# A change to a kernel

A Trainium2 kernel in raw Bass. Each change is traced through the code before it is run; then its result is given, and at the end why.

## The inputs

From the reference program:

~~~python
D_MODEL = 1024
BATCH = 1
SEQ = 256
DEPTH = 2
N_MIXERS = 2
N_A = (DEPTH + N_MIXERS - 1) // N_MIXERS
N_B = DEPTH // N_MIXERS
RWKV_HEAD = 64
RWKV_HEADS = D_MODEL // RWKV_HEAD
D_DECAY_LORA = max(32, int(round(1.8 * D_MODEL ** 0.5 / 32)) * 32)
D_AAA_LORA = max(32, int(round(1.8 * D_MODEL ** 0.5 / 32)) * 32)
D_MV_LORA = max(32, int(round(1.3 * D_MODEL ** 0.5 / 32)) * 32)
D_GATE_LORA = max(32, int(round(0.6 * D_MODEL ** 0.8 / 32)) * 32)
GN_EPS = RWKV_HEAD * 1e-5
ATT_HEADS = 16
ATT_HEAD_DIM = D_MODEL // ATT_HEADS
KV_LATENT = 128
IDX_HEADS = 8
IDX_DIM = 64
TOPK_MAX = 256
TOPK_DIV = 4
Q_BLOCK = 128
DSA_PROJ = ATT_HEADS * ATT_HEAD_DIM + KV_LATENT + IDX_HEADS * IDX_DIM + IDX_DIM + IDX_HEADS
REL_BUCKETS = 32
REL_MAX_DIST = 128
FFN_HIDDEN = -(-8 * D_MODEL // (3 * 256)) * 256
DEEPNORM_ALPHA = (2 * DEPTH) ** 0.25
DEEPNORM_BETA = (8 * DEPTH) ** -0.25
LN_EPS = 1e-5
DEPTH_2 = 4
N_MIXERS_2 = 3
N_FOX_LAYERS = (DEPTH_2 + 2) // 3
def setup_inputs(seed=0):
    out = dict(first_inputs(seed))
    for name, value in second_inputs(seed + 1).items():
        if name != "x":
            out[name + "_2"] = value
    return out
def setup_inputs(seed=0):
    import zlib
    import numpy as np
    out = dict(_drawn_inputs(seed))
    spreads = {}
    factors = {'rwkv_w1': 5.678,
     'rwkv_w2': 6.048,
     'rwkv_a1': 2.706,
     'rwkv_a2': 2.688,
     'rwkv_k_k': 5.525,
     'rwkv_k_a': 3.451,
     'rwkv_lnx_g': 4.338,
     'rwkv_lnx_b': 4.184,
     'dsa_kv_norm': 6.44,
     'fox_q_gain_2': 8.0,
     'fox_k_gain_2': 8.0,
     'gla_o_gain_2': 4.555,
     'gdn_o_gain_2': 5.702}
    for name, (base, spread) in spreads.items():
        noise = np.random.default_rng([zlib.crc32(name.encode()), seed]).standard_normal(out[name].shape)
        drawn = base * np.exp(spread * noise) if base else spread * noise
        out[name] = jnp.asarray(drawn.astype(out[name].dtype))
    for name, factor in factors.items():
        out[name] = (out[name] * factor).astype(out[name].dtype)
    return out
~~~

## The kernel

This version passes the check below. Parts that the changes do not touch are left out, as marked.

~~~python
from contextlib import ExitStack, contextmanager
import numpy as np
import concourse.bass as bass
from concourse import mybir
F32 = mybir.dt.float32
F32R = mybir.dt.float32r
U32 = mybir.dt.uint32
ALU = mybir.AluOpType
ACT = mybir.ActivationFunctionType
AX_X = mybir.AxisListType.X
P = 128
T = 256
NT = T // P
D = 1024
KD = D // P
COLS = 512
# ... lines 17 to 58 left out
class Core:
# ... lines 60 to 82 left out
        self.ps = ctx.enter_context(nc.psum_tensor("ps", [P, 8, COLS], F32))
# ... lines 84 to 109 left out
        hi = self.hth_at if at_hi is None else at_hi
# ... lines 111 to 115 left out
    def plan(self, name, w, blocks, direct=False):
        ktot = w.shape[0] // P
        job = []
# ... lines 119 to 130 left out
        self.jobs.setdefault(name, []).extend(job)
# ... lines 132 to 158 left out
    def split_lo(self, dve, hi, lo, c):
# ... lines 160 to 163 left out
        self.nc.vector.tensor_tensor(lo[:, s, 0:c["nk"], 0:c["width"]], self.raw[:, c["slot"], 0:c["nk"], 0:c["width"]],
                                     hi[:, s, 0:c["nk"], 0:c["width"]].bitcast(F32), ALU.subtract).then_inc(self.lo_done, 1)
    def keep_warm(self, n, bank=3, moving=None):
# ... lines 167 to 169 left out
    def products(self, c, j, t, hi, lo, xh, xl, out, start, stop):
        nc, s, w, k, tok = self.nc, c["idx"] % NSPL, c["width"], c["k0"] + j, slice(t * P, t * P + P)
        nc.tensor.matmul(out(t)[:, 0:w], xh[:, k, tok], hi[:, s, j, 0:w], start=start, stop=False)
        nc.tensor.matmul(out(t)[:, 0:w], xh[:, k, tok], lo[:, s, j, 0:w], start=False, stop=False)
        return nc.tensor.matmul(out(t)[:, 0:w], xl[:, k, tok], hi[:, s, j, 0:w], start=False, stop=stop)
    def mm_block(self, pe, blk, hi, lo, xh, xl, out, ready=None, stop=True, between=None):
        for i, c in enumerate(blk):
            pe.wait_ge(self.lo_done, c["idx"] + 1)
            for t in range(NT):
                if ready is not None:
                    ready(t, c["k0"] + c["nk"])
                for j in range(c["nk"]):
                    r = self.products(c, j, t, hi, lo, xh, xl, out, c is blk[0] and j == 0,
                                      stop and c is blk[-1] and j == c["nk"] - 1)
            r.then_inc(self.used, 1)
            if between is not None:
                between(i)
    def mm_tiles(self, pe, blk, hi, lo, xh, xl, out, tail, tile0=None, ready=None, between=None):
        head, tail = blk[:len(blk) - tail], blk[len(blk) - tail:]
        self.mm_block(pe, head, hi, lo, xh, xl, out, ready, stop=False)
        for t in range(NT):
            for i, c in enumerate(tail):
# ... lines 192 to 195 left out
                for j in range(c["nk"]):
                    end = c is tail[-1] and j == c["nk"] - 1
                    r = self.products(c, j, t, hi, lo, xh, xl, out, not head and i == 0 and j == 0, end)
# ... lines 199 to 202 left out
                    if between is not None:
                        between(t, i, j)
# ... lines 205 to 208 left out
        def sem(what):
            if what not in sems:
                sems[what] = nc.alloc_semaphore(f"{name}_{what}", num=self.numbers.pop(0))
            return sems[what]
# ... lines 213 to 221 left out
        self.eng, self.sem, self.n = eng, sem, 0
# ... lines 223 to 233 left out
class Ada:
    def __init__(self, core, at, items, sums, turn, turn_at=0):
        self.core, self.items = core, items
        self.sums = core.ps[:, sums, :]
        self.turned = core.ps[:, turn, turn_at:turn_at + 4 * len(items)]
        self.part = [core.place("ada_part", [P, COLS], at + 2048 * i) for i in range(min(2, len(items)))]
    def pe_sums(self, pe, sem, n):
        core = self.core
# ... lines 242 to 244 left out
        for c in core.mod[l, b]:
            pe.wait_ge(core.wsem[c["slot"]], core.landed(c))
            for j in range(c["nk"]):
                k = c["k0"] + j
                r = core.nc.tensor.matmul(self.sums[32 * j:32 * j + 32, :], core.condz[:, k, :],
                                          core.raw[:, c["slot"], j, :], start=(k < KG), stop=(k >= KG))
            r.then_inc(core.direct, 1)
    def pe_turn(self, pe, sem, n):
        core = self.core
        pe.wait_ge(sem("ada_part"), n + 1)
        for j in range(COLS // P):
            r = core.nc.tensor.matmul(self.turned[:, 4 * n + j:4 * n + j + 1], self.part[n % 2][:, j * P:j * P + P],
                                      core.c("ones")[:, 0:1], start=True, stop=True)
        r.then_inc(sem("ada_turn"), 1)
    def act_part(self, act, sem, n):
        core = self.core
# ... lines 261 to 264 left out
        core.nc.scalar.copy(self.part[n % 2][:, :], self.sums).then_inc(sem("ada_part"), 1)
    def dve_cols(self, dve, sem):
        core, nb = self.core, COLS // P
# ... lines 268 to 270 left out
        while n < len(self.items):
# ... lines 272 to 276 left out
            core.nc.vector.scalar_tensor_tensor(core.modc[:, l, nb * b:nb * b + w], self.turned[:, nb * n:nb * n + w], one(b),
# ... lines 278 to 283 left out
    nc, a, ps = core.nc, core.a, core.ps
# ... lines 285 to 362 left out
class Splits:
    def __init__(self, core, names, ahead=None):
        self.core = core
        self.hi, self.lo = core.split_rings()
        self.chunks = [c for name in names for blk in core.jobs[name] for c in blk]
        taken = core.ahead.pop(names[0], 0)
        if taken:
            self.hi, self.lo = core.rings
        core.rings = self.hi, self.lo
# ... lines 372 to 384 left out
    def dve(self, dve, n):
        while self.done["dve"] < min(n, len(self.chunks)):
            self.core.split_lo(dve, self.hi, self.lo, self.chunks[self.done["dve"]])
# ... lines 388 to 390 left out
class Turned:
    def __init__(self, core, split, src):
        self.core, self.split, self.src = core, split, src
        self.hi, self.lo = core.act_pair()
    def pe(self, pe, sem):
        nc, ps = self.core.nc, self.core.ps
# ... lines 397 to 409 left out
    def dve(self, dve, sem):
        for b in range(KD // 2):
# ... lines 412 to 415 left out
            self.core.nc.vector.tensor_tensor(self.lo[:, two, :], halves(self.core.ps[:, 4 + b, :]), self.hi[:, two, :].bitcast(F32),
# ... lines 417 to 419 left out
    def between(self, pe, sem):
        return None
class Out:
    def __init__(self, core, tag, split, name, src, base=0, gate=None, tmp=None):
        self.core, self.tag, self.split, self.src, self.base, self.gate, self.tmp = core, tag, split, src, base, gate, tmp
        self.job = core.jobs[name]
        self.e0, self.e1 = split.last(self.job[0]), split.last(self.job[1])
    def s(self, sem, what):
        return sem(f"{self.tag}_{what}")
    def bank(self, n, t):
        return 2 * ((self.base + n) % 2) + t
    def pe(self, pe, sem, between=None):
        core, s, y = self.core, self.split, self.src
        y.pe(pe, sem)
        core.mm_block(pe, self.job[0], s.hi, s.lo, y.hi, y.lo, lambda t: core.ps[:, self.bank(0, t), :], y.ready(pe, sem), between=y.between(pe, sem))
# ... lines 435 to 441 left out
        core.mm_tiles(pe, self.job[1], s.hi, s.lo, y.hi, y.lo, lambda t: core.ps[:, self.bank(1, t), :], 2, self.s(sem, "tile0"), None, between)
# ... lines 443 to 450 left out
    def dve(self, dve, sem):
        self.src.dve(dve, sem)
        self.split.dve(dve, self.e0 + 3)
        dve.wait_ge(self.core.used, self.job[0][-1]["idx"] + 1)
# ... lines 455 to 458 left out
        core, nc = self.core, self.core.nc
# ... lines 460 to 467 left out
    def tile(self, dve, sem, t):
        if t == 0:
            dve.wait_ge(self.s(sem, "tile0"), 1)
        else:
            dve.wait_ge(self.core.used, self.job[1][-1]["idx"] + 1)
        self.residual(dve, sem, 1, t)
class Norm:
    def __init__(self, core, tag, out, name, at):
        self.core, self.tag, self.out, self.job, self.split = core, tag, out, core.jobs[name], out.split
        self.hi, self.lo = core.act_pair()
        self.first = out.split.first(self.job[0])
        st = core.place("nstat", [P, 64], at)
# ... lines 480 to 490 left out
    def turn(self, pe, sem, src, t):
        core, nc, ps = self.core, self.core.nc, self.core.ps
        for h in range(2):
            for j in range(4):
                k = 4 * h + j
                r = nc.tensor.transpose(ps[:, 4 + 2 * t + h, j * P:j * P + P], src[:, t, k * P:k * P + P], core.c("ident"))
            r.then_inc(self.s(sem, "turn"), 1)
    def block(self, pe, sem, between):
        core, s = self.core, self.split
        core.mm_tiles(pe, self.job[0], s.hi, s.lo, self.hi, self.lo, lambda t: core.ps[:, self.out.bank(0, t), :], 2, None,
                      lambda t, k: pe.wait_ge(self.s(sem, "xlo"), 2 * t + k // 4), between)
    def bank(self, t, h, j):
        return self.core.ps[:, 4 + 2 * t + h, j * P:j * P + P]
    def scaled_high(self, act, sem, scale, t, h):
        act.wait_ge(self.s(sem, "turn"), 2 * t + h + 1)
# ... lines 506 to 509 left out
    def scaled_low(self, dve, sem, scale, t, h):
        dve.wait_ge(self.s(sem, "xhi"), 2 * t + h + 1)
        for j in range(4):
            k, tok = 4 * h + j, slice(t * P, t * P + P)
            r = self.core.nc.vector.scalar_tensor_tensor(self.lo[:, k, tok], self.bank(t, h, j), scale[:, k:k + 1], self.hi[:, k, tok].bitcast(F32),
# ... lines 515 to 529 left out
    def squares(self, act, sem):
        for t in range(NT):
            act.wait_ge(self.xdone(sem), NT + t + 1)
            self.core.nc.scalar.activation(self.dump[:, t, :], self.core.x[:, t, :], ACT.Square, accum_out=self.ss[:, t:t + 1]).then_inc(self.s(sem, "ss"), 1)
# ... lines 534 to 582 left out
class LnRms(Norm):
    def __init__(self, core, tag, out, name, ln, scale, at, after):
        super().__init__(core, tag, out, name, at + 8192)
        self.ln, self.scale, self.after = ln, scale, after
# ... lines 587 to 593 left out
    def pe(self, pe, sem):
        def between(t, i, j):
# ... lines 596 to 602 left out
        self.block(pe, sem, between)
    def act(self, act, sem):
# ... lines 605 to 609 left out
        for t in range(NT):
            self.core.nc.scalar.activation(self.dump[:, t, :], self.core.x[:, t, :], ACT.Square, accum_out=self.ss[:, t:t + 1]).then_inc(self.s(sem, "ss"), 1)
# ... lines 612 to 638 left out
class Ln(Norm):
    def __init__(self, core, tag, out, name, ln, mod, at, after=None):
        super().__init__(core, tag, out, name, at + 16384)
        self.ln, self.mod, self.after = ln, mod, after
# ... lines 643 to 651 left out
    def pe(self, pe, sem):
        def between(t, i, j):
# ... lines 654 to 660 left out
        self.block(pe, sem, between)
    def high(self, act, sem, t, h):
        nc, tok, four = self.core.nc, slice(t * P, t * P + P), slice(4 * h, 4 * h + 4)
        act.wait_ge(self.s(sem, "turn"), 2 * t + h + 1)
# ... lines 665 to 670 left out
    def low(self, dve, sem, t, h):
        tok, four = slice(t * P, t * P + P), slice(4 * h, 4 * h + 4)
        dve.wait_ge(self.s(sem, "xhi"), 2 * t + h + 1)
        self.core.nc.vector.tensor_tensor(self.lo[:, four, tok], self.full[:, four, tok], self.hi[:, four, tok].bitcast(F32),
# ... lines 675 to 690 left out
        nc, core = self.core.nc, self.core
# ... lines 692 to 709 left out
        nc, core = self.core.nc, self.core
# ... lines 711 to 723 left out
class Rest:
    def __init__(self, core, norm, dst, side, scaled, silu=None):
        self.core, self.norm, self.dst, self.side, self.scaled, self.silu = core, norm, dst, side, scaled, silu
        self.split, self.job = norm.split, norm.job
    def run(self, who, n, eng, sem):
        if (who, n) in self.side:
            self.side[who, n](eng, sem)
    def bank(self, n, t):
        return self.norm.out.bank(n, t)
    def pe(self, pe, sem):
        core, s, x = self.core, self.split, self.norm
        x.pe(pe, sem)
        self.run("pe", 0, pe, sem)
# ... lines 737 to 743 stand in the diff
        if self.scaled:
            act.wait_ge(self.norm.s(sem, "rms"), 1)
        at = 0
        for n, blk in enumerate(self.job):
            w = blk[0]["width"]
            plain = w if self.silu is None else max(0, min(w, self.silu - at))
            self.split.act(act, self.split.last(blk) + NSPL)
            act.wait_ge(self.core.used, blk[-1]["idx"] + 1)
            for t in range(NT):
                scale = self.norm.rs[:, t:t + 1] if self.scaled else 1.0
# ... lines 754 to 759 left out
            self.run("act", n, act, sem)
            at += w
    def dve(self, dve, sem):
        self.norm.dve(dve, sem)
        for n, blk in enumerate(self.job):
            self.split.dve(dve, self.split.last(blk) + NSPL)
            self.run("dve", n, dve, sem)
    def pool(self, pool, sem):
        self.norm.pool(pool, sem)
        self.run("pool", 0, pool, sem)
class Gated:
    def __init__(self, core, norm, gh, gl, at):
        self.core, self.norm, self.hi, self.lo = core, norm, gh, gl
        self.split, self.job, self.nb = norm.split, norm.job, len(norm.job)
        self.act_s = core.place("ffn_s", [P, 2, NT, T], at)
        self.h_s = core.place("ffn_h", [P, 2, NT, T], at + 4096)
    def bank(self, n, t):
        return self.core.ps[:, self.norm.out.bank(n, t), :]
    def turn(self, pe, sem, n):
        pe.wait_ge(sem("h"), NT * (n + 1))
        if n >= 2:
            pe.wait_ge(sem("glo"), n - 1)
        for j in range(2):
            for t in range(NT):
                r = self.core.nc.tensor.transpose(self.core.ps[:, 4 + n % 2, j * T + t * P:j * T + t * P + P],
                                                  self.h_s[:, n % 2, t, j * P:j * P + P], self.core.c("ident"))
        r.then_inc(sem("hturn"), 1)
    def pe(self, pe, sem):
        core, s, x = self.core, self.split, self.norm
        x.pe(pe, sem)
        for n in range(1, self.nb):
            if n >= 2:
                pe.wait_ge(sem("h"), NT * (n - 1))
            core.mm_block(pe, self.job[n], s.hi, s.lo, x.hi, x.lo, lambda t: self.bank(n, t))
            self.turn(pe, sem, n - 1)
        pe.wait_ge(sem("h"), NT * (self.nb - 1))
    def between(self, pe, sem):
# ... lines 797 to 799 left out
    def act(self, act, sem):
        nc, at = self.core.nc, self.split.first(self.job[0])
# ... lines 802 to 804 left out
        self.norm.act(act, sem)
        for n in range(self.nb):
            self.split.act(act, at + 2 * n + 4)
            act.wait_ge(self.core.used, self.job[n][-1]["idx"] + 1)
# ... lines 809 to 816 left out
    def dve(self, dve, sem):
        nc, at = self.core.nc, self.split.first(self.job[0])
        def low(n):
            dve.wait_ge(sem("ghi"), n + 1)
            nc.vector.tensor_tensor(self.lo[:, 2 * n:2 * n + 2, :], halves(self.core.ps[:, 4 + n % 2, :]),
                                    self.hi[:, 2 * n:2 * n + 2, :].bitcast(F32), ALU.subtract).then_inc(sem("glo"), 1)
        self.norm.dve(dve, sem)
# ... lines 824 to 838 left out
class Tiles:
    def __init__(self, core, src, banks):
        self.core, self.src, self.banks = core, src, banks
        self.hi, self.lo = core.act_pair()
    def turn(self, pe, sem, t):
        core, nc, ps = self.core, self.core.nc, self.core.ps
        for h in range(2):
            for j in range(4):
                k = 4 * h + j
                r = nc.tensor.transpose(ps[:, self.banks[t] + h, j * P:j * P + P], self.src[:, t, k * P:k * P + P], core.c("ident"))
            r.then_inc(sem("y_turn"), 1)
    def four(self, x, t, h):
        return x[:, 4 * h:4 * h + 4, t * P:t * P + P]
    def bank(self, t, h):
        return self.core.ps[:, self.banks[t] + h, :].rearrange("p (k t) -> p k t", t=P)
# ... lines 854 to 856 left out
    def low(self, dve, sem, t, h):
        dve.wait_ge(sem("y_hi"), 2 * t + h + 1)
        self.core.nc.vector.tensor_tensor(self.four(self.lo, t, h), self.bank(t, h), self.four(self.hi, t, h).bitcast(F32),
                                          ALU.subtract).then_inc(sem("y_lo"), 1)
class OutTiles(Out):
    def __init__(self, core, split, name, y):
        super().__init__(core, "y", split, name, y)
        self.list = [c for blk in self.job for c in blk]
    def bank(self, n, t):
        return 2 * (1 - t) + n % 2
    def part(self, pe, sem, m, t):
        core, s, c, y = self.core, self.split, self.list[m], self.src
# ... lines 869 to 871 left out
        for j in range(KG):
            r = core.products(c, j, t, s.hi, s.lo, y.hi, y.lo, lambda t: core.ps[:, self.bank(m // 2, t), :],
# ... lines 874 to 878 left out
    def pe(self, pe, sem, between=None):
# ... lines 880 to 898 left out
def stage_seam(core, before, name, scale, at, dst, side, silu=None, ahead=None):
# ... lines 900 to 906 left out
    body = Rest(core, Rms(core, "m", out, name, scale, at), dst, side, True, silu)
    with core.stage(f"{prev}_{name}") as (block, sem):
        @block.sync
        def _(sp):
            core.issue(sp, out.job[-1][-1]["g"] + 1)
            sp.wait_ge(sem("y_turn"), 4)
            body.run("sync", 0, sp, sem)
            core.issue(sp, body.job[-1][-1]["g"] + 1 + NRAW)
# ... lines 915 to 934 left out
def stage_ffn(core, l, before, name, dst, side, scale=None, at=None, silu=None, ahead=None, bias=None):
# ... lines 936 to 944 left out
    back = Out(core, "z", split, f"ffn_out{l}", Gated(core, ln, gh, gl, gy), 1, (l, GT2), tmp)
    if scale is None:
        norm = Ln(core, "n", back, name, (l, 1), (l + 1, SH1, SC1), lead, ln)
    else:
        norm = LnRms(core, "n", back, name, (l, 1), scale, at, ln)
    body = Rest(core, norm, dst, side, scale is not None, silu)
    with core.stage(f"{prev}_{name}") as (block, sem):
        @block.sync
        def _(sp):
            core.issue(sp, out.job[-1][-1]["g"] + 1)
            sp.wait_ge(sem("y_turn"), KD // 2)
            ln.sync(sp, sem)
            core.issue(sp, back.job[0][0]["g"] + 1)
            norm.sync(sp, sem)
            core.issue(sp, body.job[0][0]["g"] + 1 + NRAW)
            sp.wait_ge(core.used, back.job[-1][-1]["idx"] + 1)
            if bias is not None:
                BiasTable(core).fetch(sp, sem, bias)
            body.run("sync", 0, sp, sem)
            core.issue(sp, body.job[-1][-1]["g"] + 1 + NRAW)
# ... lines 965 to 979 left out
def stage_last(core, before):
# ... lines 981 to 983 left out
    core.at_end = True
    with core.stage("last") as (block, sem):
        @block.sync
        def _(sp):
            dst = core.a["out"].rearrange("a (i p) d -> p (a i) d", p=P)
            core.issue(sp, out.job[-1][-1]["g"] + 1)
# ... lines 990 to 1020 left out
def stage_rwkv_in(core, m, h, dx, xs, low_w):
    nc, a, ps = core.nc, core.a, core.ps
    w1, a1, g1 = low_w
    job = [blk for n in "rkv" for blk in core.jobs[f"rwkv_{n}"]]
    chunks = [c for blk in job for c in blk]
    per = len(chunks) // 3
    used = lambda n: chunks[n]["idx"] + 1
    hi, lo = core.split_rings()
    xh, xl = core.act_pair()
    part = [slice(q * KG, q * KG + KG) for q in range(2)]
    with core.stage("rwkv_in") as (block, sem):
# ... lines 1032 to 1056 left out
        def _(pe):
            core.keep_warm(12, 3, core.x[:, 0, 0:COLS])
            for n, blk in enumerate(job):
# ... lines 1060 to 1062 left out
                core.mm_block(pe, blk, hi, lo, xh, xl, lambda t: ps[:, 2 * (n % 2) + t, :], ready)
# ... lines 1064 to 1077 left out
        def _(dve):
# ... lines 1079 to 1091 left out
            steps(lambda c: core.split_lo(dve, hi, lo, c), lambda n: None, operand, mixed)
            mixed(3)
def stage_rwkv_lora(core, m, w, h, dx, xs, low_w, at, items):
    nc, a, ps = core.nc, core.a, core.ps
    w1, a1, g1 = low_w
    kk, rows, st = w["kk"], w["rows"], w["st"]
# ... lines 1098 to 1202 left out
def stage_rwkv_prepare(core, m, w, items):
    nc, a, ps = core.nc, core.a, core.ps
# ... lines 1205 to 1208 left out
    with core.stage("rwkv_prepare") as (block, sem):
# ... lines 1210 to 1213 left out
        def _(pe):
# ... lines 1215 to 1220 left out
            pe.wait_ge(sem("exps"), 2)
# ... lines 1222 to 1225 left out
            pe.wait_ge(sem("exps"), 3)
# ... lines 1227 to 1230 left out
        def _(act):
            act.wait_ge(sem("cum"), 2)
            for t in range(NT):
# ... lines 1234 to 1236 left out
                nc.scalar.activation(ep[:, t, :], c_in, ACT.Exp).then_inc(sem("exps"), 1)
                nc.scalar.activation(en[:, t, :], c_in, ACT.Exp, scale=-1.0).then_inc(sem("exps"), 1)
                nc.scalar.activation(ex[:, t, :], c_ex, ACT.Exp).then_inc(sem("exps"), 1)
# ... lines 1240 to 1248 left out
        def _(dve):
# ... lines 1250 to 1253 left out
            for t in range(NT):
                dve.wait_ge(sem("exps"), 3 * t + 3)
# ... lines 1256 to 1261 left out
class MidMemory:
    def __init__(self, core, m, w):
# ... lines 1264 to 1266 left out
        self.turned = core.place("turned", [P, 2 * NT, KD, 2, P], at)
# ... lines 1268 to 1280 left out
def stage_rwkv_mid(core, m, w, items):
    nc, ps = core.nc, core.ps
    mm = MidMemory(core, m, w)
    gram, turned, kgram, low, up, state = mm.gram, mm.turned, mm.kgram, mm.low, mm.up, mm.state
# ... lines 1285 to 1295 left out
    half = lambda r_: slice(r_ * COLS, r_ * COLS + COLS)
# ... lines 1297 to 1299 left out
    with core.stage("rwkv_mid") as (block, sem):
# ... lines 1301 to 1308 left out
        def _(pe):
# ... lines 1310 to 1318 left out
            def turn(u):
                t, p = units[u]
                if u >= 2:
                    pe.wait_ge(sem("turned"), u - 1)
                for i, src in enumerate((w["kk"], m.r, m.a, m.k)):
                    r = nc.tensor.transpose(ps[:, u % 2, i * P:i * P + P], src[:, t, p * P:p * P + P], core.c("ident"))
                r.then_inc(sem("turn"), 1)
            def grams(u, i, done):
                t, p = units[u]
                for x in range(2):
                    ch = slice(64 * x, 64 * x + 64)
                    r = nc.tensor.matmul(ps[:, pair_bank(u) + x, i * T:i * T + T], turned[ch, 2 + t, p, i, :],
                                         turned[ch, 1 - t, p, :, :].rearrange("p a t -> p (a t)"), start=True, stop=True)
                r.then_inc(sem(done), 1)
            def b_grams(u):
                pe.wait_ge(sem("turned"), u + 1)
# ... lines 1335 to 1476 left out
        def _(act):
# ... lines 1478 to 1499 left out
            def square(q):
# ... lines 1501 to 1504 left out
                nc.scalar.activation(mm.square[:, r_, :], Y[:, t, half(r_)], ACT.Square).then_inc(sem("square"), 1)
            for u, (t, p) in enumerate(units):
                act.wait_ge(sem("turn"), u + 1)
                nc.scalar.copy(turned[:, slots(t), p, :, :].rearrange("p i a t -> p i (a t)"),
                               ps[:, u % 2, :].rearrange("p (i t) -> p i t", i=2)).then_inc(sem("turned"), 1)
# ... lines 1510 to 1573 left out
        def _(dve):
# ... lines 1575 to 1616 left out
            def y(q):
# ... lines 1618 to 1621 left out
                v.tensor_tensor(Y[:, t, half(r_)], Y[:, t, half(r_)], ps[:, r_, :], ALU.add).then_inc(sem("y"), 1)
# ... lines 1623 to 1629 left out
            def right(r_):
                dve.wait_ge(sem("rhs_mm"), r_ + 1)
                v.tensor_tensor(rhs[1][:, half(r_)], rhs[1][:, half(r_)], ps[:, r_, :], ALU.add).then_inc(sem("rhs"), 1)
# ... lines 1633 to 1644 left out
            def gated(q):
# ... lines 1646 to 1653 left out
                v.tensor_tensor(out, out, gl[:, t, half(r_)], ALU.mult).then_inc(sem("out"), 1)
                dve.wait_ge(sem("out"), 3 * q + 2)
                v.tensor_tensor(out, out, bvg[:, t, half(r_)], ALU.add).then_inc(sem("out"), 1)
# ... lines 1657 to 1724 left out
class BiasTable:
    def __init__(self, core):
        self.core = core
# ... lines 1728 to 1737 left out
    def store(self, pool, sem):
        a, gpsimd = self.core.a, self.core.nc.gpsimd
        pool.wait_ge(sem("u"), 1)
        gpsimd.dma_start(a["bias_row"], self.u).then_inc(sem("row"), 16)
        pool.wait_ge(sem("row"), 16)
# ... lines 1743 to 1746 left out
def stage_dsa_prepare(core, w, items):
    nc, a, ps = core.nc, core.a, core.ps
    proj, st, ckv, kdup = w["proj"], w["st"], w["ckv"], w["kdup"]
# ... lines 1750 to 1752 left out
    with core.stage("dsa_prepare") as (block, sem):
# ... lines 1754 to 1776 left out
                r.then_inc(sem("turn"), 1)
# ... lines 1778 to 1780 left out
        def _(act):
            for t in range(NT):
                nc.scalar.activation(ckv[:, t, :], proj[:, t, c_kv:c_kv + LAT], ACT.Square, accum_out=st[:, t:t + 1]).then_inc(sem("ss"), 1)
# ... lines 1784 to 1787 left out
                act.wait_ge(sem("turn"), b + 1)
# ... lines 1789 to 1815 left out
    nc, ps = core.nc, core.ps
# ... lines 1817 to 1883 left out
def stage_dsa_attend(core, w, items):
    nc, ps = core.nc, core.ps
# ... lines 1886 to 1888 left out
    with core.stage("dsa_attend") as (block, sem):
# ... lines 1890 to 1927 left out
                r.then_inc(sem("turn"), 1)
# ... lines 1929 to 1945 left out
        def _(dve):
            def top(n):
# ... lines 1948 to 1952 left out
                    dve.wait_ge(sem("turn"), n - 1)
                for j in range(4):
                    nc.vector.tensor_tensor_reduce(out=lg[:, n % 2, j, 0:nk],
                                                   in0=ps[:, 2 * (n % 2) + j // 2, (j % 2) * T:(j % 2) * T + nk],
                                                   in1=bm[:, n % 2, j, 0:nk], scale=1.0, scalar=-3.0e38,
                                                   op0=ALU.add, op1=ALU.max, accum_out=mx[:, 4 * n + j:4 * n + j + 1]).then_inc(sem("max"), 1)
# ... lines 1959 to 1973 left out
                dve.wait_ge(sem("turn"), n + 1)
# ... lines 1975 to 1984 left out
        def _(act):
            def exps(n):
                t, g = units[n]
                nk = P * (t + 1)
                act.wait_ge(sem("nmax"), n + 1)
                for j in range(4):
                    nc.scalar.activation(lg[:, n % 2, j, 0:nk], lg[:, n % 2, j, 0:nk], ACT.Exp,
                                         bias=mx[:, 32 + 4 * n + j:33 + 4 * n + j],
                                         accum_out=sm[:, 4 * n + j:4 * n + j + 1]).then_inc(sem("exp"), 1)
            exps(0)
            for n in range(len(units)):
                if n + 1 < len(units):
                    exps(n + 1)
# ... lines 1998 to 2037 left out
def fox_sides(core, w, i):
    nc, a, ps = core.nc, core.a, core.ps
    st, sq, gains, fb, lf, tmp = w["st"], w["sq"], w["gains"], w["fb"], w["lf"], w["tmp"]
# ... lines 2041 to 2043 left out
    side = {}
    def on(eng, n):
        def add(fn):
            side[eng, n] = fn
# ... lines 2048 to 2093 left out
    def squares(s):
        def fn(act, sem):
# ... lines 2096 to 2102 left out
            nc.scalar.activation(sq[:, :, :], qk[s], ACT.Square).then_inc(sem("sq"), 1)
        return fn
    def sums(s):
        def fn(dve, sem):
            dve.wait_ge(sem("sq"), s + 1)
            nc.vector.reduce_sum(st[:, 16 * s:16 * s + 16], by_head(sq), axis=AX_X).then_inc(sem("sums"), 1)
            dve.wait_ge(sem("sums"), s + 1)
# ... lines 2110 to 2125 left out
    def norm(s):
        def fn(dve, sem):
# ... lines 2128 to 2130 left out
            nc.vector.tensor_tensor(x, x, bc_in(rn, P), ALU.mult).then_inc(sem("norm"), 1)
        return fn
    def turn(s):
        def fn(pe, sem):
            pe.wait_ge(sem("norm"), s + 1)
            pe.wait_ge(sem("gains"), 2)
            if s:
                pe.wait_ge(sem("qk_out"), KD // 2)
            for b in range(KD // 2):
                for j in range(2):
                    for t in range(NT):
                        k = 2 * b + j
                        r = nc.tensor.transpose(ps[:, 4 + b, j * T + t * P:j * T + t * P + P], qk[s][:, t, k * P:k * P + P], core.c("ident"))
                r.then_inc(sem("qk_turn"), 1)
        return fn
    def turned(s):
# ... lines 2147 to 2154 left out
    for s in range(2):
        side["act", 2 + 2 * s] = squares(s)
        side["dve", 3 + 2 * s] = sums(s)
        side["dve", 4 + 2 * s] = norm(s)
        side["pe", 5 + 2 * s] = turn(s)
        side["act", 5 + 2 * s] = turned(s)
    return side
class FoxMix(Mixer):
    def __init__(self, core, w):
        self.core, self.w = core, w
        self.y = Tiles(core, w["o"], (0, 4))
        self.units = [(t, g) for t in range(NT) for g in range(2)]
    def bank(self, n):
        return (0, 1, 2, 0)[n]
# ... lines 2169 to 2180 left out
    def turn(self, pe, sem, n):
        core, t = self.core, self.units[n][0]
        pe.wait_ge(sem("exp"), 4 * (n + 1))
        if n >= 2:
            pe.wait_ge(sem("pt"), n)
        for b in range(t + 1):
            for j in range(4):
                bank = 4 + n if t == 0 else 4 + b
                r = core.nc.tensor.transpose(core.ps[:, bank, j * P:j * P + P], self.w["lg"][:, n, j, b * P:b * P + P], core.c("ident"))
        r.then_inc(sem("turn"), 1)
# ... lines 2191 to 2222 left out
    def act(self, act, sem, split):
# ... lines 2224 to 2226 left out
        for n, (t, g) in enumerate(self.units):
            act.wait_ge(sem("nmax"), n + 1)
            for j in range(4):
                nk = P * (t + 1)
                nc.scalar.activation(lg[:, n, j, 0:nk], lg[:, n, j, 0:nk], ACT.Exp, bias=mx[:, 16 + 4 * n + j:17 + 4 * n + j],
                                     accum_out=sm[:, 4 * n + j:4 * n + j + 1]).then_inc(sem("exp"), 1)
# ... lines 2233 to 2239 left out
        eng.wait_ge(sem("turn"), n + 1)
        if n >= 2:
            eng.wait_ge(sem("o_mm"), n - 1)
        bank = 4 + n if t == 0 else 4
        copy(pt[:, n % 2, 0:t + 1, :, :].rearrange("p b h t -> p b (h t)"), self.core.ps[:, bank:bank + 1 + t, :]).then_inc(sem("pt"), 1)
    def dve(self, dve, sem, split):
        nc, w = self.core.nc, self.w
        lg, mx, sm, o = w["lg"], w["mx"], w["sm"], w["o"]
        def top(n):
            t, g = self.units[n]
            dve.wait_ge(sem("logits"), n + 1)
            for j in range(4):
                nc.vector.tensor_tensor_reduce(out=lg[:, n, j, 0:P * (t + 1)], in0=self.cell(n, j), in1=w[f"gate{t}"][:, 4 * g + j, :],
                                               scale=1.0, scalar=-3.0e38, op0=ALU.add, op1=ALU.max,
                                               accum_out=mx[:, 4 * n + j:4 * n + j + 1]).then_inc(sem("max"), 1)
# ... lines 2255 to 2282 left out
def fox(core, layer, i, before):
# ... lines 2284 to 2302 left out
    w["sq"] = core.place("sq", [P, NT, D], at)
# ... lines 2304 to 2312 left out
LH = 4
LV = 256
GLA_N = 3 * D + 16
def gla_sides(core, w, i):
    nc, a, ps = core.nc, core.a, core.ps
    q, k, gl, la, tmp = w["q"], w["k"], w["gl"], w["la"], w["tmp"]
    ep, en, qt, kt, glt, up = w["ep"], w["en"], w["qt"], w["kt"], w["glt"], w["up"]
    side = {}
    def on(eng, n):
        def add(fn):
            side[eng, n] = fn
# ... lines 2324 to 2379 left out
    def _(pe, sem):
# ... lines 2381 to 2383 left out
        for h in range(LH):
# ... lines 2385 to 2388 left out
    def _(act, sem):
        for t in range(NT):
            act.wait_ge(sem("cum"), t + 1)
            nc.scalar.activation(ep[:, t, :], ps[:, (4, 7)[t], :], ACT.Exp, scale=1.0 / 16).then_inc(sem("exps"), 1)
            nc.scalar.activation(en[:, t, :], ps[:, (4, 7)[t], :], ACT.Exp, scale=-1.0 / 16).then_inc(sem("exps"), 1)
        act.wait_ge(sem("across"), 1)
        nc.scalar.activation(w["across"][:, :], ps[:, 5, 0:LH], ACT.Exp, scale=1.0 / 16).then_inc(sem("across_e"), 1)
    @on("dve", 4)
    def _(dve, sem):
        dve.wait_ge(sem("taken"), 3 * NT)
        for t in range(NT):
            dve.wait_ge(sem("exps"), 2 * t + 2)
# ... lines 2401 to 2403 left out
    def _(pe, sem):
        pe.wait_ge(sem("fold"), 4)
        pe.wait_ge(sem("across_e"), 1)
        for b in range(LH):
# ... lines 2408 to 2413 left out
    def _(act, sem):
        for b in range(LH):
            act.wait_ge(sem("qk_turn"), b + 1)
            nc.scalar.copy((qt, kt)[b // 2][:, 2 * (b % 2):2 * (b % 2) + 2, :], ps[:, 4 + b, :].rearrange("p (k t) -> p k t", t=T)).then_inc(sem("qk_out"), 1)
    return side
class GlaMix(Mixer):
    def __init__(self, core, w):
        self.core, self.w = core, w
        self.y = Tiles(core, w["o"], (0, 4))
    def values(self, pe, sem, t):
        w = self.w
        for h in range(LH):
# ... lines 2426 to 2430 left out
    def pe(self, pe, sem, out):
        nc, ps, w = self.core.nc, self.core.ps, self.w
        for t in range(NT):
            tok = slice(t * P, t * P + P)
            for h in range(LH):
                r = nc.tensor.matmul(ps[:, t, h * P:h * P + P], w["kt"][:, h, tok], w["qt"][:, h, tok], start=True, stop=True)
            r.then_inc(sem("gram"), 1)
        for h in range(LH):
# ... lines 2439 to 2446 left out
        self.core.keep_warm(4, 6)
        pe.wait_ge(sem("oz"), 2)
        self.y.turn(pe, sem, 0)
        out.part(pe, sem, 0, 0)
        out.part(pe, sem, 1, 0)
        pe.wait_ge(sem("oz"), 4)
        self.y.turn(pe, sem, 1)
        out.part(pe, sem, 2, 0)
    def act(self, act, sem, split):
        nc, ps, w = self.core.nc, self.core.ps, self.w
        def squares(t):
            act.wait_ge(sem("o_mm"), t + 1)
            for h in range(LH):
                nc.scalar.activation(w["sq"][:, t, h, :], ps[:, 2 + 2 * t + h // 2, (h % 2) * LV:(h % 2) * LV + LV], ACT.Square,
                                     accum_out=w["st"][:, LH * t + h:LH * t + h + 1]).then_inc(sem("sq"), 1)
        split.act(act, 3)
        squares(0)
        squares(1)
        for t in range(NT):
            for h in range(2):
                self.y.high(act, sem, t, h)
    def dve(self, dve, sem, split):
        nc, ps, w = self.core.nc, self.core.ps, self.w
        st, z, o = w["st"], w["z"], w["o"]
        def mean(t):
            dve.wait_ge(sem("sq"), LH * (t + 1))
            nc.vector.tensor_scalar(st[:, 8 + LH * t:8 + LH * t + LH], st[:, LH * t:LH * t + LH], 1.0 / LV, RMS_EPS, ALU.mult, ALU.add).then_inc(sem("ms_o"), 1)
        def scaled(t):
            dve.wait_ge(sem("rstd_o"), t + 1)
            dve.wait_ge(sem("gz"), t + 1)
            for c in range(2):
                for h in (2 * c, 2 * c + 1):
                    cols = slice(h * LV, h * LV + LV)
                    r = nc.vector.scalar_tensor_tensor(o[:, t, cols], ps[:, 2 + 2 * t + c, (h % 2) * LV:(h % 2) * LV + LV],
                                                       st[:, 8 + LH * t + h:9 + LH * t + h], z[:, t, cols], ALU.mult, ALU.mult)
                r.then_inc(sem("oz"), 1)
        nc.vector.memset(w["at"][:, :, :, :], 0.0).then_inc(sem("zero"), 1)
        dve.wait_ge(sem("zero"), 1)
        for t in range(NT):
            dve.wait_ge(sem("gram"), t + 1)
            nc.vector.copy_predicated(w["at"][:, t, :, :], bc_out(self.core.c("tri"), LH).bitcast(U32),
# ... lines 2488 to 2492 left out
        for t in range(NT):
            x = z[:, t, :].rearrange("p (h j) -> p h j", j=LV)
            nc.vector.tensor_tensor(x, x, bc_out(w["rows"][:, :], LH), ALU.mult).then_inc(sem("gz"), 1)
# ... lines 2496 to 2504 left out
    def pool(self, pool, sem):
        st = self.w["st"]
        for t in range(NT):
            four = slice(8 + LH * t, 8 + LH * t + LH)
            pool.wait_ge(sem("ms_o"), t + 1)
            self.core.nc.gpsimd.tensor_tensor(st[:, four], st[:, four], self.core.c("mhalf")[:, 0:LH], ALU.pow).then_inc(sem("rstd_o"), 1)
def gla(core, layer, i, before):
# ... lines 2512 to 2526 left out
    for name, shape in (("glt", [33, T]), ("up", [33, COLS]), ("la", [P, NT, COLS]), ("tmp", [P, NT, COLS]), ("ep", [P, NT, COLS]),
                        ("en", [P, NT, COLS]), ("across", [P, LH]), ("qt", [P, LH, T]), ("kt", [P, LH, T])):
# ... lines 2529 to 2535 left out
    for name, shape in (("at", [P, NT, LH, P]), ("state", [P, LH, LV]), ("sq", [P, NT, LH, LV]), ("st", [P, 16])):
# ... lines 2537 to 2544 left out
def gdn_sides(core, w, i):
    nc, ps = core.nc, core.ps
    u, ut, acc = w["u"], w["ut"], w["acc"]
    side = {}
    def turn(pe, sem, c):
        pe.wait_ge(sem("taken"), NT * (c + 2))
        if c:
            pe.wait_ge(sem("ut"), 2 * c)
        for b in range(2):
            for j in range(2):
                for t in range(NT):
                    k = 4 * c + 2 * b + j
                    r = nc.tensor.transpose(ps[:, 4 + b, j * T + t * P:j * T + t * P + P], u[:, t, k * P:k * P + P], core.c("ident"))
            r.then_inc(sem("u_turn"), 1)
    def turned(act, sem, c):
# ... lines 2560 to 2564 left out
    def conv(dve, sem, c):
# ... lines 2566 to 2568 left out
        if c >= 2:
            dve.wait_ge(sem("back"), 2 * (c - 1))
# ... lines 2571 to 2584 left out
    def back(pe, sem, c):
        pe.wait_ge(sem("silu"), c + 1)
        if c == 0:
            pe.wait_ge(sem("gc"), 4)
        if c:
            pe.wait_ge(sem("back"), 2 * c)
        for b in range(2):
            for j in range(2):
                for t in range(NT):
                    r = nc.tensor.transpose(ps[:, 6 + b, t * T + j * P:t * T + j * P + P], acc[:, c % 2, 2 * b + j, t * P:t * P + P], core.c("ident"))
            r.then_inc(sem("turn_back"), 1)
    def backed(act, sem, c):
        for b in range(2):
            act.wait_ge(sem("turn_back"), 2 * c + b + 1)
            at = (2 * c + b) * T
            nc.scalar.copy(u[:, :, at:at + T], ps[:, 6 + b, :].rearrange("p (i d) -> p i d", d=T)).then_inc(sem("back"), 1)
    def step(eng, c, first, last):
        def fn(e, sem):
            if c > 0 and last[0] is silu:
                silu(e, sem, c - 1)
            if c < 2:
                first(e, sem, c)
            if c > 0:
                last[-1](e, sem, c - 1)
        return fn
    def also(eng, n, fn):
        before = side.get((eng, n))
        def both(e, sem):
            if before is not None:
                before(e, sem)
# ... lines 2615 to 2621 stand in the diff
    a, ab, st, g, sc, vec, sq = core.a, w["ab"], w["st"], w["g"], w["sc"], w["vec"], w["sq"]
    am, qk, rows = w["am"], w["qk"], w["row_bc"]
    small = lambda at: ps[:, 7, at:at + NT * VH].rearrange("p (i h) -> p i h", h=VH)
    by_head = lambda x: x.rearrange("p (h j) -> p h j", j=P)
    def vectors(sp, sem):
        sp.dma_start(vec[:, 0, :], a["gdn_a_log_2"][i:i + 1, :].broadcast_to([P, VH])).then_inc(sem("vec"), 16)
        sp.dma_start(vec[:, 1, :], a["gdn_dt_bias_2"][i:i + 1, :].broadcast_to([P, VH])).then_inc(sem("vec"), 16)
        sp.dma_start(w["rows"][:, :], a["gdn_o_gain_2"][i:i + 1, :].broadcast_to([P, P])).then_inc(sem("gain"), 16)
    def softplus(dve, sem):
        v = nc.vector
# ... lines 2632 to 2663 left out
            nc.tensor.matmul(ps[:, 7, 16 + 8 * t:24 + 8 * t], core.c("after"), g[:, t, :], start=True, stop=True)
# ... lines 2665 to 2677 left out
    def spread(pool, sem):
# ... lines 2679 to 2685 left out
        src = bass.AP(tensor=a["gate_rows"].tensor, offset=0, ap=[[0, P], [T, VH], [1, T]])
        nc.gpsimd.dma_start(rows[:, :, :], src).then_inc(sem("row_in"), 16)
        pool.wait_ge(sem("row_in"), 16)
        for t in range(NT):
            add(am[:, VH * t:VH * t + VH, :], rows[:, :, t * P:t * P + P], bc_out(core.c("strict"), VH), ALU.add).then_inc(sem("row"), 1)
        for t in range(NT):
            add(qk[:, VH * t:VH * t + VH, :], rows[:, :, t * P:t * P + P], bc_out(core.c("incl_t"), VH), ALU.subtract).then_inc(sem("row"), 1)
        pool.wait_ge(sem("gain"), 16)
        pool.wait_ge(sem("qk_ms"), 1)
        add(st[:, 16:32], st[:, 16:32], core.c("mhalf")[:, 0:16], ALU.pow).then_inc(sem("rn"), 1)
        for t in range(NT):
# ... lines 2697 to 2707 stand in the diff
                    if turned:
                        r = nc.scalar.activation(qk[:, n, :], qk[:, n, :], ACT.Exp, scale=-1.0, bias=w["ngc"][:, t, h:h + 1])
                    else:
                        r = nc.scalar.activation(am[:, n, :], am[:, n, :], ACT.Exp, bias=w["gc"][:, t, h:h + 1])
                    r.then_inc(sem("dec_t" if turned else "dec"), 1)
        return fn
    def squares(act, sem):
        act.wait_ge(sem("back"), 4)
        for t in range(NT):
            nc.scalar.activation(sq[:, t, :], u[:, t, 0:2 * QH * P], ACT.Square).then_inc(sem("sq"), 1)
    def sums(dve, sem):
        dve.wait_ge(sem("sq"), 2)
        nc.vector.reduce_sum(st[:, 0:16], sq[:, :, :].rearrange("p i (h j) -> p (i h) j", j=P), axis=AX_X).then_inc(sem("sums"), 1)
        dve.wait_ge(sem("sums"), 1)
        nc.vector.tensor_scalar(st[:, 16:32], st[:, 0:16], RMS_EPS, None, ALU.add).then_inc(sem("qk_ms"), 1)
    def norm(dve, sem):
        dve.wait_ge(sem("rn"), 1)
        for t in range(NT):
            for s_ in range(2):
                x = by_head(u[:, t, s_ * QH * P:(s_ + 1) * QH * P])
                nc.vector.scalar_tensor_tensor(x, x, float(P ** -0.5) if s_ == 0 else 1.0,
                                               bc_in(st[:, 16 + 8 * t + 4 * s_:20 + 8 * t + 4 * s_], P), ALU.mult, ALU.mult).then_inc(sem("norm"), 1)
    side["sync", 0] = vectors
    side["pool", 0] = spread
    also("dve", 0, softplus)
    also("act", 0, logs)
    also("dve", 1, gate)
    before = side["pe", 2]
    side["pe", 2] = lambda pe, sem: (cums(pe, sem), before(pe, sem))
    first = side["act", 2]
# ... lines 2738 to 2747 stand in the diff
        def put(name, shape):
            nonlocal at
            t = core.place(name, shape, at)
            at += -(-int(np.prod(shape[1:])) * 4 // 32) * 32
            return t
        self.qkt = put("qkt", [P, 2 * QH, T])
        self.kdec = put("kdec", [P, VH, P])
        self.up = put("up", [P, NT * VH, P])
        self.ut = core.place("ut", [P, VH, T + 3], at)
        assert at + VH * (T + 3) * 4 <= core.s1 - 16384
# ... lines 2758 to 2776 left out
class GdnMix(Mixer):
    def __init__(self, core, w, at):
        self.core, self.w, self.mm = core, w, GdnMemory(core, at)
        self.y = Tiles(core, w["o"], (0, 4))
    def pe(self, pe, sem, out):
        core, nc, ps, w, mm = self.core, self.core.nc, self.core.ps, self.w, self.mm
# ... lines 2783 to 2785 left out
        def turn(s, t, bank):
            for h in range(QH):
                c0 = (s * QH + h) * P
                r = nc.tensor.transpose(ps[:, bank, h * P:h * P + P], u[:, t, c0:c0 + P], core.c("ident"))
            r.then_inc(sem("g_turn"), 1)
# ... lines 2791 to 2943 left out
    def act(self, act, sem, split):
        core, nc, ps, w, mm = self.core, self.core.nc, self.core.ps, self.w, self.mm
        heads = lambda x: x.rearrange("p (h j) -> p h j", j=P)
        half = lambda c: slice(c * COLS, c * COLS + COLS)
# ... lines 2948 to 2994 left out
        def squares(t):
            for c in range(2):
                act.wait_ge(sem("g_o" if t else "g_o_mm"), c + 1)
                src = w["o"][:, 1, half(c)] if t else ps[:, 4 + c, :]
                nc.scalar.activation(w["sq"][:, t, half(c)], src, ACT.Square).then_inc(sem("g_sq"), 1)
# ... lines 3000 to 3022 left out
    def dve(self, dve, sem, split):
        core, nc, ps, w, mm = self.core, self.core.nc, self.core.ps, self.w, self.mm
        heads = lambda x: x.rearrange("p (h j) -> p h j", j=P)
        half = lambda c: slice(c * COLS, c * COLS + COLS)
        by_pair = lambda x, t: x[:, VH * t:VH * t + VH, :].rearrange("p (h r) j -> p h r j", r=2)
        heads8 = lambda b: ps[:, b, :].rearrange("p (i c) -> p i c", c=64)
        am, up, low, z, o, st = w["am"], mm.up, mm.low, w["z"], w["o"], w["st"]
# ... lines 3030 to 3081 left out
        def root(t):
            dve.wait_ge(sem("g_sq"), 2 * t + 2)
            v.reduce_sum(st[:, 8 * t:8 * t + 8], heads(w["sq"][:, t, :]), axis=AX_X).then_inc(sem("g_total"), 1)
# ... lines 3085 to 3119 left out
        for c in range(2):
            dve.wait_ge(sem("g_o_mm"), c + 3)
            v.tensor_tensor(heads(o[:, 1, half(c)]), heads(ps[:, 2 + c, :]), mm.qs[:, 4 * c:4 * c + 4, :], ALU.add).then_inc(sem("g_o"), 1)
# ... lines 3123 to 3129 left out
        core, nc, ps, w, mm = self.core, self.core.nc, self.core.ps, self.w, self.mm
        heads = lambda x: x.rearrange("p (h j) -> p h j", j=P)
        by_pair = lambda x, t: x[:, VH * t:VH * t + VH, :].rearrange("p (h r) j -> p h r j", r=2)
        qk, up, u, z, st = w["qk"], mm.up, w["u"], w["z"], w["st"]
# ... lines 3134 to 3154 left out
def gdn(core, layer, i, before):
# ... lines 3156 to 3184 left out
    w["row_bc"], w["sq"] = core.place("row_bc", [P, VH, T], at), core.place("sq", [P, NT, D], at + 8192)
    stage_seam(core, before, f"gdn_in{i}", scale, at, dst, gdn_sides(core, w, i))
    w["sq"] = w["am"].rearrange("p (i h) j -> p i (h j)", i=NT)
# ... lines 3188 to 3199 left out
        core.mod[l, b] = core.jobs[f"ada{l}"][-1]
# ... lines 3201 to 3223 left out
        core = Core(nc, a, ctx)
# ... lines 3225 to 3227 left out
        before = rwkv(core, first, later)
        before = dsa(core, last, before)
# ... lines 3230 to 3257 left out
~~~

## The check

Each version is built for the chip and then run in the instruction-level simulator with its race detector on. The run must end, and the outputs must be finite and agree with the reference within bounds. A version can fail by a data race, a semaphore race, a deadlock, NaN or inf, wrong values, a read of memory that it has not written, or a refusal by the build. The simulator fills memory that was never written with NaN and refuses most reads of bytes that still belong to an earlier tile. The race detector takes semaphore waits and drains, with what follows from them, as order. Queue order serves between TensorE's matmuls and transposes, except in the row-tile case below; on another engine it does not order a compute instruction's write after an earlier compute instruction's read, whatever the distance. It also counts as data races, when nothing orders them, two engines on one PSUM bank and 32-partition quadrant, reads included; two matmuls from different row tiles of one tiling mode into one bank and quadrant; and two Pool instructions in which different Q7 cores both read or both write the same 16 partitions, the cores being counted from each operand's start partition. A wait on an engine's compute instruction covers its earlier compute instructions. Most reads of SBUF or PSUM bytes last written under another tensor's name are refused, padding included.

## Change 1, to the kernel above

~~~diff
--- before.py
+++ after.py
@@ -737,7 +737,8 @@
         for n in range(1, len(self.job)):
             if n >= 2:
                 pe.wait_ge(sem("taken"), NT * (n - 1))
-            core.mm_block(pe, self.job[n], s.hi, s.lo, x.hi, x.lo, lambda t: core.ps[:, self.bank(n, t), :])
+            core.mm_block(pe, self.job[n], s.hi, s.lo, x.hi, x.lo, lambda t: core.ps[:, self.bank(n, t), :],
+                          between=lambda i: self.run("pe half", n, pe, sem) if i == 0 else None)
             self.run("pe", n, pe, sem)
     def act(self, act, sem):
         self.norm.act(act, sem)
@@ -2615,7 +2616,9 @@
             fn(e, sem)
         side[eng, n] = both
     for c in range(3):
-        side["pe", c + 2] = step("pe", c, turn, (back,))
+        if c < 2:
+            side["pe", c + 2] = lambda pe, sem, c=c: turn(pe, sem, c)
+            side["pe half", c + 4] = lambda pe, sem, c=c: back(pe, sem, c)
         side["act", c + 2] = step("act", c, turned, (silu, backed))
         if c < 2:
             side["dve", c + 2] = lambda dve, sem, c=c: conv(dve, sem, c)
@@ -2697,11 +2700,9 @@
             pool.wait_ge(sem("dec"), VH * t + VH)
             x = am[:, VH * t:VH * t + VH, :]
             add(x, x, bc_in(w["nbeta"][:, t, :], P), ALU.mult).then_inc(sem("decay"), 1)
-    def exps(turned):
+    def exps(turned, tiles):
         def fn(act, sem):
-            if not turned:
-                act.wait_ge(sem("row"), 2)
-            for t in range(NT):
+            for t in tiles:
                 act.wait_ge(sem("row"), 2 * turned + t + 1)
                 for h in range(VH):
                     n = VH * t + h
@@ -2738,10 +2739,11 @@
     side["act", 2] = lambda act, sem: (decays(act, sem), first(act, sem))
     also("dve", 3, cut)
     also("act", 4, squares)
-    also("act", 4, exps(False))
-    also("dve", 5, sums)
-    also("act", 5, exps(True))
-    also("dve", 6, norm)
+    also("act", 4, exps(False, (0,)))
+    also("dve", 4, sums)
+    also("act", 5, exps(False, (1,)))
+    also("act", 5, exps(True, (0, 1)))
+    also("dve", 5, norm)
     return side
 class GdnMemory:
     def __init__(self, core, at):
~~~

### Trace

1. The diff, in order.
- `Rest.pe`: `mm_block` gets a `between` callback, running `("pe half", n)` after chunk 0 of block n; the block writes banks 0 to 3.
- `gdn_sides` loop: the `step` entries of PE at 2, 3, 4 become `turn(0)` at 2, `turn(1)` at 3, `back(0)` at half 4, `back(1)` at half 5; banks 4/5 and 6/7, semaphores `u_turn`, `turn_back`.
- `exps`: takes `tiles`; the opening `wait_ge(sem("row"), 2)` goes; buffers `am`, `qk`, semaphores `dec`, `dec_t`.
- Registration: `exps(False)` splits over act 4 and act 5, `sums` moves from dve 5 to dve 4, `norm` from dve 6 to dve 5; buffers `sq`, `st`, `u`.

2. Do all keys get run? `Rest.dve` runs `run("dve", n)` for n over the job, and the passing code kept `norm` at 6, so the job has at least 7 blocks if that norm is to happen. PE's loop from 1 therefore reaches 4 and 5. `mm_block` calls `between(i)` at once, inside the iteration, so the captured `n` is the current one. The new lambdas bind `c=c` and take `(pe, sem)`, as `run` passes. `before = side["pe", 2]` still finds `turn(0)`. Other side dictionaries hold no "pe half" key in the printed lines and `run` skips missing keys.

3. Were any operations lost? Old PE: n=2 `turn(0)`; n=3 `turn(1)`, `back(0)`; n=4 `back(1)`. The same four run now. `turn(0)` waits `taken` 4, `turn(1)` waits `taken` 6 and `ut` 2. `turn_back` still reaches 2, then 4.

4. Do transposes in the middle of an accumulation group spoil it? Chunk 0 of block 4 opens groups in a pair of banks among 0 to 3; `back` writes `ps[:, 6 + b, ...]`. The Trainium skill's page on PSUM says a start clears bits only in the 2 KiB bank written, for the quadrants touched. Banks 6 and 7 are other banks, so chunk 1 with `start=False` still adds. The `used` increment is attached to the last matmul of chunk 0, ahead of the transposes, and does not cover them. The groups survive.

5. Banks 6 and 7 against their readers. `back(0)` waits `gc` 4 before overwriting bank 7, as before and later in PE order. `back(1)` waits `back` 2, that is both `backed(0)` copies of banks 6 and 7. `backed(c)` waits `turn_back` 2c+b+1: 1, 2, then 3, 4. While ScalarE reads bank 6 for b=0, PE writes bank 7. Their source `acc[:, c % 2]` is slot 0, then slot 1, each behind `silu` c+1. No unordered pair appears.

6. Can act 3 and PE block 4 wait on each other? Act 3 performs its splits, takes block 3, then runs `silu(0)`, `turned(1)`, `backed(0)`. The last needs `turn_back` 2, now issued after chunk 0 of block 4. Block 4 starts on `taken` 6, from act blocks 0 to 2. Its chunk 0 needs `lo_done`: act issued the high part in `split.act(last(blk 3) + NSPL)` before `run`, and DVE does the low part in `split.dve` of n=3 before `conv(1)`. The value of `NSPL` is left out, but `Out.dve` already goes `e0 + 3` ahead while block 0 is live, so the next block's first chunk is covered. Inside `back(0)`, `silu` 1 is issued ahead of `backed(0)` on act. `turned(1)` needs `u_turn` 4, from `turn(1)` before block 4. The chain runs one way.

7. The same for block 5. It starts on `taken` 8, which act 3 supplies before its side work. Its chunk 0 is split at n=4, by both engines, before their side calls. `back(1)` needs `silu` 2: act 4 runs `silu(1)` before `backed(1)`, and its input comes from `conv(1)` at dve 3. `back` then reaches 4, and `squares` starts. Block 6 needs `taken` 10, given before act 4's side work. No cycle.

8. DVE now stops in `sums` at n=4. It waits `sq` 2, from act 4's `squares`, which needs `back(1)` in half 5. Could that PE point need DVE after `sums`? Only chunk 0 of block 5 does, and step 7 has it split already. Chunk 1 follows `back(1)` and does not hold it up. `sums` then posts `qk_ms`.

9. `norm` at dve 5 waits `rn` 1. Pool issues `rn` after `row_in`, four `row` adds, `gain` and `qk_ms`, and before the first `dec` wait. `gain` comes from sync 0. The head of `spread` and `cut` are left out; no printed registration puts a feeder for it beyond dve 3 or PE 2. Nothing in this chain needs dve 6.

10. Does the earlier `norm` collide on `u`? It rewrites columns 0 to 1023. ScalarE wrote them in `backed` and read them in `squares`; `sq` 2 is observed by `sums` before `norm` on DVE, and `rn` follows. PE's reads of `u` in `turn` precede the whole chain through `u_turn`. For `st`, 0:16 and 16:32 are written by DVE, 16:32 is raised by Pool behind `qk_ms`, then read behind `rn`.

11. The removed wait. Pool's adds write `am` 0:8 (`row` 1), `am` 8:16 (`row` 2), `qk` 0:8 (3), `qk` 8:16 (4). Act 4 with t=0 waits `row` 1 and rewrites only `am` 0:8; Pool's second add may overlap in time but writes `am` 8:16 and reads `rows` and a constant. Act 5 with t=1 waits `row` 2. The turned form waits 3 and 4. All these increments come from one engine, in order, and value 1 can only be the first add. The bias `gc` is ordered by `back(0)`'s wait for `gc` 4, ahead of `turn_back`; the wait at 3 of the turned form is unaltered.

12. Pool waits `dec` 8 then 16. Act 4 gives 8, act 5 gives 16 before the turned loop. Pool multiplying `am` 0:8 overlaps ScalarE on `am` 8:16 only. The counts `VH * t + VH` match.

13. Weighing: the riskiest new ordering is act's `backed(1)` and DVE's `sums`, both waiting on a transpose placed inside block 5; the splits issued ahead of the side calls close it. The riskiest access is the t=0 exponential with `row` at 1, closed by disjoint slots. Remaining doubt sits in the unprinted `Splits` and `spread` lines. The forecast is that the version passes.

Verdict before the run: it passes the check (chance of passing: 88 in 100).

### Result

The version read memory that it had not written, or went out of bounds.

~~~text
RuntimeError: Attempt to read data for sbuf tensor sq_193_9471 (id: 205) accessed memory that's potentially conflicting with
  - squares_199_9477 (line 105, 
~~~

## Trying a fix

The message says that a read of `sq` met bytes still belonging to `squares`; its tail after `line 105,` is cut. `squares` is likely the norm's square scratch. Printed code reads `sq` only in `sums`, which waits `sem("sq")` for 2. In a seam the mixer before it runs in the same stage, here `GlaMix`, and its `act` raises `sem("sq")` once per head and tile, NT * LH = 8 times, long before. So the wait is already met. At dve 5 the splits of that block, issued on ScalarE after act 4's `squares`, likely ordered the read; `also("dve", 4, sums)` removed that cover. Step 8 took the wait of 2 for act 4's squares. The repair needs a count of its own: a new name at both ends holds whichever mixer comes before. No other printed name of `gdn_sides` is shared with `GlaMix`.

~~~diff
--- before.py
+++ after.py
@@ -2716,7 +2716,7 @@
         act.wait_ge(sem("back"), 4)
         for t in range(NT):
-            nc.scalar.activation(sq[:, t, :], u[:, t, 0:2 * QH * P], ACT.Square).then_inc(sem("sq"), 1)
+            nc.scalar.activation(sq[:, t, :], u[:, t, 0:2 * QH * P], ACT.Square).then_inc(sem("qk_sq"), 1)
     def sums(dve, sem):
-        dve.wait_ge(sem("sq"), 2)
+        dve.wait_ge(sem("qk_sq"), 2)
         nc.vector.reduce_sum(st[:, 0:16], sq[:, :, :].rearrange("p i (h j) -> p (i h) j", j=P), axis=AX_X).then_inc(sem("sums"), 1)
         dve.wait_ge(sem("sums"), 1)
~~~

Only the two squares of `gdn_sides` raise `qk_sq`, so `sums` now starts after both have written `sq`, and `qk_ms`, `rn` and `norm` follow. `GlaMix` keeps its waits of 4 and 8 on `sq`. The new risk is one more semaphore from `self.numbers`, whose length is left out, and a real wait in DVE at block 4, which needs chunk 0 of block 5 already split. Both look covered, so a pass is likely. Chance of passing: 83 in 100.

The patched version passed the check.

The run confirms that a count of its own keeps `sums` behind both squares; a chip did not run it. The patch cures the fault and gives up no overlap that was sound, only one more semaphore. That `GlaMix` shares this stage, and that splits covered the old place, rests partly on left-out lines. `fox_sides` also counts its squares on `sem("sq")`: rename there too, should `GlaMix` ever precede it.

## Why change 1 failed

The deciding rule is that a wait for at least a count is met by any increments of that semaphore, and `sem(what)` returns one semaphore per name in a stage. Before the change, likely only the splits issued at block 5, ahead of its side work, held the sum back. A chip could be harmed too: nothing in the printed code then holds the sum behind the squares, and the Trainium skill's architecture page says that engines synchronize only through semaphores. Sums of stale bytes could reach `qk_ms` and `rn`.

The trace in hindsight. Step 8 is where it went wrong: "It waits `sq` 2, from act 4's `squares`". The producer was taken from the nearest matching name, without counting the other increments of that name in the stage.

Step 10 repeats the error with "`sq` 2 is observed by `sums` before `norm` on DVE": that wait proves nothing about the gdn squares, so neither the read of `sq` nor the order of `norm` behind ScalarE's reads of `u` was established. Step 13 rests on both.

The shared name stands in the passing kernel as well, where the place of `sums` at dve 5 likely protected the read. The trace treated the move from 5 to 4 as a deadlock question alone. It named no fault at all, and the patched version needed only the new name at both ends, with `sums` left at dve 4.

To carry over. When a wait is moved earlier in a stage whose semaphores are looked up by name, count every increment of that name in the whole stage, the preceding mixer's included, and check whether the threshold is already met and only the old position kept the order.
